# A change to a kernel

A Trainium2 kernel in raw Bass. Each change is traced through the code before it is run; then its result is given, and at the end why.

## The inputs

From the reference program:

~~~python
D_MODEL = 1024
BATCH = 1
SEQ = 512
DEPTH = 2
N_A_LAYERS = DEPTH // 2
N_B_LAYERS = DEPTH - N_A_LAYERS
D_FF = 4 * D_MODEL
NORM_EPS = 1e-6
NEG = -1e30
DIFF_HEAD_DIM = 64
DIFF_HEADS = D_MODEL // (2 * DIFF_HEAD_DIM)
Q_BLOCK = 128
REL_BUCKETS = 32
REL_MAX_DIST = 128
REL_HEADS = 2 * DIFF_HEADS
NSA_HEAD_DIM = 64
NSA_HEADS = D_MODEL // NSA_HEAD_DIM
NSA_KV_HEADS = 4
NSA_GROUP = NSA_HEADS // NSA_KV_HEADS
CMP_LEN = 32
CMP_STRIDE = 16
CMP_HIDDEN = 256
SLC_LEN = 64
SLC_TOPK = 16
SLC_FORCED_LOCAL = 2
FORCE_BONUS = 1e4
WINDOW = 512
NSA_Q_BLOCK = 32
NSA_IN_COLS = NSA_HEADS * NSA_HEAD_DIM + 3 * NSA_HEADS
KV_COLS = 6 * NSA_KV_HEADS * NSA_HEAD_DIM
DEPTH_2 = 1
D_MIX = D_MODEL
SSD_WIDTH = D_MIX // 2
SSD_HEAD_DIM = 64
SSD_HEADS = SSD_WIDTH // SSD_HEAD_DIM
SSD_GROUPS = 2
SSD_STATE = 128
SSD_CONV = 4
SSD_CHUNK = 128
ATTN_WIDTH = D_MIX // 4
ATTN_HEAD_DIM = 64
ATTN_HEADS = ATTN_WIDTH // ATTN_HEAD_DIM
ATTN_BLOCK = 128
CONV_KERNEL = 31
N_EXPERT_GROUPS = 4
def setup_inputs(seed=0):
    out = dict(first_inputs(seed))
    for name, value in second_inputs(seed + 1).items():
        if name != "x":
            out[name + "_2"] = value
    return out
def setup_inputs(seed=0):
    import zlib
    import numpy as np
    out = dict(_drawn_inputs(seed))
    spreads = {}
    factors = {'attn_norm': 4.241,
     'a_subln': 5.806,
     'kv_ada_b': 6.801,
     'kv_norm': 8.0,
     'cmp_pos': 4.323,
     'norm_mix_g_2': 5.763,
     'ssd_conv_b_2': 6.833,
     'ssd_d_2': 64.0,
     'ssd_norm_g_2': 8.0,
     'fox_f_bias_2': 48.872,
     'fox_norm_g_2': 8.0,
     'cm_conv_b_2': 8.0,
     'cm_ln_g_2': 8.0,
     'cm_ln_b_2': 8.0,
     'norm_ffn_g_2': 5.463,
     'b_router_group_2': 8.0,
     'b_router_expert_2': 8.0,
     'final_norm_g_2': 8.287}
    for name, (base, spread) in spreads.items():
        noise = np.random.default_rng([zlib.crc32(name.encode()), seed]).standard_normal(out[name].shape)
        drawn = base * np.exp(spread * noise) if base else spread * noise
        out[name] = __import__('jax').numpy.asarray(drawn.astype(out[name].dtype))
    for name, factor in factors.items():
        out[name] = (out[name] * factor).astype(out[name].dtype)
    return out
~~~

## The kernel

This version passes the check below. Parts that the changes do not touch are left out, as marked.

~~~python
import math
from contextlib import ExitStack
import numpy as np
import concourse.bass as bass
from concourse import mybir
F32 = mybir.dt.float32
I32 = mybir.dt.int32
U32 = mybir.dt.uint32
ACT = mybir.ActivationFunctionType
ALU = mybir.AluOpType
AX = mybir.AxisListType
P = 128
T = 512
NT = T // P
D = 1024
KT = D // P
CH = 4096
RING = 4
EPS = 1e-6
# ... lines 20 to 39 left out
STREAM = {}
def stream_plan():
    at = 0
# ... lines 43 to 49 left out
VEC = {}
def vec_plan():
    at = 0
# ... lines 53 to 67 left out
    at = 0
# ... lines 69 to 77 left out
    def __init__(self, eng, sem, base=0):
        self.eng, self.sem, self.base, self.n = eng, sem, base, 0
    def link(self, ins):
        self.n += 1
        ins.then_inc(self.sem, 1)
        self.eng.wait_ge(self.sem, self.base + self.n)
# ... lines 84 to 92 left out
    def sem(self, name):
        s = self.stack.enter_context(self.nc.semaphore(name))
        self.sems.append(s)
        return s
# ... lines 97 to 102 left out
    at, n = VEC[name]
    return m.vec[0:rows, at:at + n]
def con(m, name, rows=P):
    at, n = CON[name]
# ... lines 107 to 109 left out
def load_stream(m, sp, n0, n1):
    first, count = STREAM["nsa"]
# ... lines 112 to 132 left out
    at, n = STREAM[name]
# ... lines 134 to 142 left out
        last = pe.matmul(out[:, j:j + 1], acc[:, j * P:(j + 1) * P], m.ones[:, 0:1],
                         start=True, stop=True)
    return last
def phase_start(nc, m):
    at, n = STREAM["ada_a"]
    with Phase(nc) as ph:
        sem = ph.sem
        small, consts, xin, sig, chn, acc_ready, row_sum, mod_done, bias_mm, bias_sb, lamc, sqd, summed, rooted, inverse = (
# ... lines 151 to 154 left out
        acc = m.big[:, 0:1024].rearrange("p (b n) -> p b n", b=2)
        lamt = m.big[:, 11000:11000 + 256]
        with nc.Block(no_gpsimd_drain=True) as block:
# ... lines 158 to 185 left out
            def _(dve):
# ... lines 187 to 205 left out
                for i in range(n):
                    chunk, full, v = ring_chunk(m, at + i)
                    dve.wait_ge(full, v)
                    if i >= 2:
                        dve.wait_ge(row_sum, i - 1)
                    accumulate_ada(m, dve, c1, chunk, m.cact, acc[:, i % 2, :], 512).then_inc(acc_ready, 1)
                    dve.wait_ge(acc_ready, i + 1)
                    dve.sem_inc(m.free[(at + i) % RING], 1)
# ... lines 214 to 220 left out
                    if i == n - 1:
                        dve.wait_ge(rooted, 1)
# ... lines 223 to 229 left out
            def _(pe):
# ... lines 231 to 235 left out
                for i in range(n):
                    if i == 2:
                        for k in range(KT):
                            pe.wait_ge(sqd, k + 1)
                            for j in range(NT):
                                last = pe.matmul(m.ps[:, 3 + j, 0:1], m.hT[:, k, j * P:(j + 1) * P], m.ones[:, 0:1],
                                                 start=(k == 0), stop=(k == KT - 1))
                        last.then_inc(summed, 1)
# ... lines 244 to 246 left out
                    sum_rows(m, pe, acc[:, i % 2, :], m.ps[:, 1 + i % 2, 0:4], 4).then_inc(row_sum, 1)
                pe.wait_ge(inverse, 1)
                spread_rows(m, pe, m.ps[:, 7, :], m.st[:, 0:NT])
def inverse_rms_rows(m, pe_done, n, dve, c1, st, sums, width, asked, rooted):
    dve.wait_ge(pe_done, n)
    if len(sums.shape) > len(st.shape):
        c1.link(dve.tensor_reduce(st, sums, AX.X, ALU.add))
        sums = st
    dve.tensor_scalar(st, sums, 1.0 / width, EPS, ALU.mult, ALU.add).then_inc(asked, 1)
    dve.wait_ge(rooted, 1)
# ... lines 257 to 260 left out
def square_sums(m, pe, sq, out):
    for i in range(NT):
        last = pe.matmul(out[:, i:i + 1], sq[:, i * P:(i + 1) * P], m.ones[:, 0:1], start=True, stop=True)
    return last
class Squares:
    def __init__(self, m, first):
        self.acc = m.hT[:, first + 2, :]
        self.last = m.hT[:, first + 1, :]
        self.at = lambda j: self.acc if j == 0 else m.hT[:, first + j % 2, :]
def square_rows(m, act, sq, scale, j, freed, sqd, tile=None):
    f = j if tile is None else tile
    if j >= 3:
        act.wait_ge(freed, j - 2)
    if scale is None:
        act.activation(sq.at(j), m.xT[:, f, :], ACT.Square).then_inc(sqd, 1)
    else:
        act.activation(sq.at(j), m.xT[:, f, :], ACT.Square, scale=scale[:, f:f + 1]).then_inc(sqd, 1)
def add_squares(dve, sq, j, sqd, freed):
    dve.wait_ge(sqd, j + 1)
    if j >= 2:
        dve.wait_ge(freed, j - 1)
    dve.tensor_tensor(sq.acc, sq.acc, sq.at(j), ALU.add).then_inc(freed, 1)
def sum_squares(m, pe, out, parts):
    for i in range(NT):
        for j, (sq, factor) in enumerate(parts):
            ins = pe.matmul(out[:, i:i + 1], sq[:, i * P:(i + 1) * P], factor[:, 0:1], start=(j == 0),
                            stop=(j == len(parts) - 1))
    return ins
def spread_rows(m, pe, out, st):
    for i in range(NT):
        ins = pe.matmul(out[:, i * P:(i + 1) * P], st[:, i:i + 1].to_broadcast([P, P]), con(m, "ident"),
                        start=True, stop=True)
    return ins
def keep_busy(m, pe, bank, n):
    for _ in range(n):
        pe.matmul(m.ps[:, bank, 0:P], con(m, "ident"), con(m, "ident"), start=True, stop=True)
def scale_rows(m, dve, outs, scaled):
    for j, (_, out) in enumerate(outs):
        for k in range(KT):
            dve.scalar_tensor_tensor(out[:, k, :], m.xT[:, k, :], m.gain[:, 8 * j + k:8 * j + k + 1], m.ps[:, 7, :],
                                     ALU.mult, ALU.mult).then_inc(scaled, 1)
def shift_rows(act, outs, scaled, h_ok):
    for j, (shift, out) in enumerate(outs):
        for k in range(KT):
            act.wait_ge(scaled, KT * j + k + 1)
            act.activation(out[:, k, :], out[:, k, :], ACT.Identity, bias=shift[:, k:k + 1]).then_inc(h_ok, 1)
# ... lines 307 to 310 left out
def phase_diff(nc, m):
    at, _ = STREAM["diff"]
# ... lines 313 to 322 left out
    sq = take(9472, 1024).rearrange("p (s t) -> p s t", s=2)
    acc = take(13568, 1024).rearrange("p (s n) -> p s n", s=2)
    st = take(14592, 64)
# ... lines 326 to 335 left out
    with Phase(nc) as ph:
        sem = ph.sem
# ... lines 338 to 343 left out
        with nc.Block(no_gpsimd_drain=True) as block:
# ... lines 345 to 515 left out
            def _(dve):
# ... lines 517 to 521 left out
                def bias(h, i):
# ... lines 523 to 584 left out
def phase_residual(nc, m, name, actT, gate, gains, parts=(), silu=()):
    at, n = STREAM[name]
    sq = Squares(m, 0)
    with Phase(nc) as ph:
        sem = ph.sem
        mm, added, sqd, freed, summed, whole, rooted, inverse = (sem(x) for x in (
# ... lines 591 to 596 left out
        with nc.Block(no_gpsimd_drain=True) as block:
# ... lines 598 to 604 left out
            def _(pe):
                for c in range(2):
                    chunk, full, v = ring_chunk(m, at + c)
# ... lines 608 to 672 left out
def phase_mlp(nc, m, name1, name2, shift, gate, cvec, mod_out, mod_bias, width, gains, inner=None):
# ... lines 674 to 677 left out
    H = T // 2
    PRODUCTS = 7
    at, n = STREAM[name1]
    fills = name1 == "mlp1_b"
    def modulation(dve, n, j0, j1, o, done, total):
        slot = n % RING
# ... lines 684 to 692 left out
    t1, t2, t4 = (quad(oflat, 4 * H * j) for j in range(3))
    s1, s2 = (oflat[:, 3072 + 512 * j:3584 + 512 * j].rearrange("p (k f) -> p k f", k=4) for j in range(2))
    s4 = m.rs[:].rearrange("p (k f) -> p k f", k=4)
    p1, u2, u3, u4 = (m.tmp[:, 1024 + H * j:1024 + H * (j + 1)] for j in range(4))
    bank = dict(P1=0, P6=1, P5=2, P7=3, P2=4, P4=5, P3=6)
    b11, b12, b21, b22 = m.hT[:, 0:4, 0:H], m.hT[:, 0:4, H:T], m.hT[:, 4:8, 0:H], m.hT[:, 4:8, H:T]
    pairs = [(c, q) for c in range(1, 8) for q in range(2)]
    def chunk1(c):
        return (at + 2 * c) % RING, 16 * ((at + 2 * c) // RING + 1)
# ... lines 702 to 705 left out
    with Phase(nc) as ph:
        sem = ph.sem
        mm, relu, cond_in, cond_ok, mod_done, chn, zeroed, hs, h_ok = (sem(s) for s in (
            "mm", "relu", "cond_in", "cond_ok", "mod_done", "chn", "zeroed", "hs", "h_ok"))
        prod, t_ok, t3_ok, s12_ok, s3_ok, s4_ok, p1_ok, u2_ok, u3_ok, u4_ok, c11, c12, c21, c22, flat = (sem(s) for s in (
# ... lines 711 to 713 left out
        with nc.Block(no_gpsimd_drain=True) as block:
# ... lines 715 to 727 left out
            def _(pe):
                def product(name, a, b):
                    out = m.ps[:, bank[name], 0:H]
                    for k in range(4):
                        ins = pe.matmul(out, a[:, k, :], b[:, k, :], start=(k == 0), stop=(k == 3))
                    ins.then_inc(prod, 1)
# ... lines 734 to 737 left out
                chunk, full, v = ring_chunk(m, at)
                pe.wait_ge(full, v)
                w = chunk.rearrange("p (k n) -> p k n", k=8)
# ... lines 741 to 748 left out
                pe.sem_inc(m.free[at % RING], 1)
                pe.wait_ge(t_ok, 1)
                pe.wait_ge(relu, 4)
                pe.wait_ge(cond_ok, 1)
                for i, (c, q) in enumerate(pairs):
                    if q == 0:
                        pe.wait_ge(m.full[chunk1(c)[0]], chunk1(c)[1])
                    a11, a12, a21, a22 = quarters(c, q)
# ... lines 757 to 762 stand in the diff
                    product("P6", s2, t2)
                    if i:
                        pe.wait_ge(u4_ok, i)
                        pe.wait_ge(c22, i)
                    product("P5", s1, t1)
                    if i:
                        pe.wait_ge(u3_ok, i)
                    pe.wait_ge(s3_ok, i + 1)
                    pe.wait_ge(t3_ok, 1)
                    product("P7", a21, b12)
                    if i:
                        pe.wait_ge(c11, i)
                    product("P2", a12, b21)
                    if i:
                        pe.wait_ge(c21, i)
                    product("P4", a22, t4)
                    if i:
# ... lines 780 to 788 stand in the diff
                    part = hid[:, f, h * H:(h + 1) * H]
                    act.activation(part, part, ACT.Relu).then_inc(flat, 1)
                    act.wait_ge(flat, n)
                    act.activation(part, part, ACT.Square)
                shift_rows(act, outs, hs, h_ok)
                act.wait_ge(cond_in, 1)
# ... lines 795 to 800 left out
                for i, (c, q) in enumerate(pairs):
                    f, g = 4 * c + q, 4 * c + 2 + q
                    act.wait_ge(prod, PRODUCTS * i + 1)
                    if i:
                        act.wait_ge(c11, i)
                    act.activation(p1, m.ps[:, bank["P1"], 0:H], ACT.Copy).then_inc(p1_ok, 1)
# ... lines 807 to 815 left out
            def _(dve):
                c1 = Chain(dve, chn)
                def sums_a(c, q):
                    a11, a12, a21, a22 = quarters(c, q)
                    if q == 0:
                        dve.wait_ge(m.full[chunk1(c)[0]], chunk1(c)[1])
                    c1.link(dve.tensor_tensor(s1, a21, a22, ALU.add))
                    dve.tensor_tensor(s2, s1, a11, ALU.subtract).then_inc(s12_ok, 1)
                    dve.tensor_tensor(a21, a11, a21, ALU.subtract).then_inc(s3_ok, 1)
                def sums_b(c, q, i):
                    dve.wait_ge(s12_ok, i + 1)
                    dve.tensor_tensor(s4, quarters(c, q)[1], s2, ALU.subtract).then_inc(s4_ok, 1)
# ... lines 828 to 833 left out
                dve.tensor_tensor(t4, b21, t2, ALU.subtract).then_inc(t_ok, 1)
                sums_a(*pairs[0])
                sums_b(*pairs[0], 0)
# ... lines 837 to 840 left out
                dve.tensor_tensor(b12, b22, b12, ALU.subtract).then_inc(t3_ok, 1)
                for i, (c, q) in enumerate(pairs):
                    f, g = 4 * c + q, 4 * c + 2 + q
                    ps = lambda name: m.ps[:, bank[name], 0:H]
                    done = PRODUCTS * i
                    dve.wait_ge(p1_ok, i + 1)
                    dve.wait_ge(prod, done + 2)
                    dve.tensor_tensor(u2, p1, ps("P6"), ALU.add).then_inc(u2_ok, 1)
                    dve.wait_ge(u2_ok, i + 1)
                    dve.wait_ge(prod, done + 3)
                    dve.tensor_tensor(u4, u2, ps("P5"), ALU.add).then_inc(u4_ok, 1)
                    dve.wait_ge(prod, done + 4)
                    dve.tensor_tensor(u3, u2, ps("P7"), ALU.add).then_inc(u3_ok, 1)
                    dve.wait_ge(u3_ok, i + 1)
                    dve.tensor_tensor(hid[:, g, H:T], u3, ps("P5"), ALU.add).then_inc(c22, 1)
                    if i + 1 < len(pairs):
                        sums_a(*pairs[i + 1])
                    dve.wait_ge(prod, done + 5)
                    dve.tensor_tensor(hid[:, f, 0:H], p1, ps("P2"), ALU.add).then_inc(c11, 1)
                    ada(c, 2 * q, 2 * q + 1)
                    dve.wait_ge(prod, done + 6)
                    dve.tensor_tensor(hid[:, g, 0:H], u3, ps("P4"), ALU.add).then_inc(c21, 1)
                    dve.wait_ge(prod, done + 7)
                    dve.wait_ge(u4_ok, i + 1)
                    dve.tensor_tensor(hid[:, f, H:T], u4, ps("P3"), ALU.add).then_inc(c12, 1)
                    if i + 1 < len(pairs):
                        sums_b(*pairs[i + 1], i + 1)
                    ada(c, 2 * q + 1, 2 * q + 2)
                dve.wait_ge(mod_done, 8 * tiles)
                dve.tensor_tensor(mod_out[:, 0:8 * tiles], mod_out[:, 0:8 * tiles], mod_bias[:, 0:8 * tiles], ALU.add)
    at2, n2 = STREAM[name2]
    sq1, sq2 = Squares(m, 0), Squares(m, 3)
    steps = [(half, c, k) for half in range(2) for c in range(4) for k in range(4)]
    order = [4 * half + j for half in range(2) for j in (2, 3, 0, 1)]
# ... lines 875 to 880 stand in the diff
        w = m.ring[:, chunk2(half, c)[0], :].rearrange("p (k n) -> p k n", k=8)
        return w[:, k, 0:256], w[:, 4 + k, 0:256], w[:, k, 256:512], w[:, 4 + k, 256:512]
    def row_quarters(c, k):
        return hid[:, 8 * c + k, 0:H], hid[:, 8 * c + k, H:T], hid[:, 8 * c + 4 + k, 0:H], hid[:, 8 * c + 4 + k, H:T]
    def sums_of(s):
        return [oflat[:, 1536 * (s % 2) + 256 * j:1536 * (s % 2) + 256 * (j + 1)] for j in range(6)]
    with Phase(nc) as ph:
        sem = ph.sem
# ... lines 889 to 894 stand in the diff
        with nc.Block(no_gpsimd_drain=True) as block:
            @block.sync
            def _(sp):
# ... lines 898 to 982 stand in the diff
                c1 = Chain(dve, chn)
                def sums(s):
                    half, c, k = steps[s]
                    a11, a12, a21, a22 = weight_quarters(half, c, k)
                    b11, b12, b21, b22 = row_quarters(c, k)
                    s1, s2, s4, t1, t2, t4 = sums_of(s)
# ... lines 989 to 995 stand in the diff
                    if half == 0:
                        c1.link(dve.tensor_tensor(t1, b12, b11, ALU.subtract))
                        dve.tensor_tensor(t2, b22, t1, ALU.subtract).then_inc(st12_ok, 1)
                        dve.tensor_tensor(a21, a11, a21, ALU.subtract).then_inc(chn, 1)
                        c1.n += 1
                        dve.tensor_tensor(b12, b22, b12, ALU.subtract).then_inc(st3_ok, 1)
                    else:
                        c1.link(dve.tensor_tensor(t2, b11, b12, ALU.add))
                        dve.tensor_tensor(t1, b22, t2, ALU.subtract).then_inc(st12_ok, 1)
                        dve.tensor_tensor(a21, a11, a21, ALU.subtract).then_inc(st3_ok, 1)
                    dve.wait_ge(st12_ok, s + 1)
                    c1.link(dve.tensor_tensor(s4, a12, s2, ALU.subtract))
                    dve.tensor_tensor(t4, b21, t2, ALU.subtract).then_inc(st4_ok, 1)
                def joined(f, h):
                    for q in range(2):
                        x = m.xT[:, f + q, h * H:(h + 1) * H]
                        ins = dve.scalar_tensor_tensor(x, cres[:, q * H:(q + 1) * H], gate[:, f + q:f + q + 1], x, ALU.mult, ALU.add)
                        c1.n += 1
                        ins.then_inc(chn, 1)
                        if f % 4 == 2 and h == 0 or f % 4 == 0 and h == 1:
                            dve.wait_ge(chn, c1.n)
                            dve.sem_inc(added, 1)
# ... lines 1018 to 1055 stand in the diff
                        sums(s + 1)
                    i = 4 * half + c
# ... lines 1058 to 1067 stand in the diff
                    g = m.gain[:, 8 * j:8 * j + 8]
                    ins = dve.scalar_tensor_tensor(g, scale, 1.0, gain, ALU.add, ALU.mult)
# ... lines 1070 to 1081 stand in the diff
                    dve.wait_ge(rooted, 2)
                    dve.reciprocal(m.st[:, NT:2 * NT], m.st[:, NT:2 * NT])
def phase_cmp(nc, m):
    at, _ = STREAM["cmp"]
    b = m.big
    hkv = m.hkv
# ... lines 1088 to 1091 left out
    with Phase(nc) as ph:
        sem = ph.sem
        kv, split, posd, fc, zeroed, act1, kc, vc, gl, done, hs, h_ok = (sem(s) for s in (
            "kv", "split", "posd", "fc", "zeroed", "act1", "kc", "vc", "gl", "done", "hs", "h_ok"))
# ... lines 1096 to 1103 left out
        with nc.Block(no_gpsimd_drain=True) as block:
# ... lines 1105 to 1113 left out
            def _(pe):
                chunk, full, v = ring_chunk(m, at)
                pe.wait_ge(full, v)
                keep_busy(m, pe, 5, 7)
                w = chunk.rearrange("p (k n) -> p k n", k=8)
# ... lines 1119 to 1132 left out
                pe.sem_inc(m.free[at % RING], 1)
                pe.wait_ge(split, 16)
                for s in range(2):
                    chunk, full, v = ring_chunk(m, at + 1 + s)
                    pe.wait_ge(full, v)
# ... lines 1138 to 1145 left out
                    pe.sem_inc(m.free[(at + 1 + s) % RING], 1)
# ... lines 1147 to 1193 left out
def phase_nsa(nc, m):
    at, _ = STREAM["nsa"]
# ... lines 1196 to 1204 left out
    slot = lambda j: m.ring[:, (at + j) % RING, 1024:1024 + 2560].rearrange("p (h n) -> p h n", h=2)
# ... lines 1206 to 1226 left out
    with Phase(nc) as ph:
        sem = ph.sem
# ... lines 1229 to 1235 left out
        with nc.Block(no_gpsimd_drain=True) as block:
# ... lines 1237 to 1438 left out
            def _(dve):
# ... lines 1440 to 1445 left out
                def bias(n, which):
# ... lines 1447 to 1459 left out
                def scale(n):
# ... lines 1461 to 1514 left out
    at = 0
# ... lines 1516 to 1523 left out
    at, n = MIX[name]
    return m.big[:, at:at + n]
def phase_mix(nc, m):
    at, _ = STREAM["mix"]
# ... lines 1528 to 1574 left out
    steps = [(g, c) for g in range(2) for c in range(NT)]
    early = lambda n: sum(1 for g, c in steps[:n + 1] if c < NT - 1)
    late = lambda n: sum(1 for g, c in steps[:n + 1] if c)
    with Phase(nc) as ph:
        sem = ph.sem
# ... lines 1580 to 1583 left out
        xt, rb, er_ok, msk, dexp, xd, bt, btc, cbt, cpr, mready, yd, st, stn, fin = (sem(s) for s in (
            "xt", "rb", "er_ok", "msk", "dexp", "xd", "bt", "btc", "cbt", "cpr", "mready", "yd", "st", "stn", "fin"))
        nbs, nbc, score, biased, fexp, inv, scaled, tr, tr_a, tr_d, pv, o_sb = (sem(s) for s in (
            "nbs", "nbc", "score", "biased", "fexp", "inv", "scaled", "tr", "tr_a", "tr_d", "pv", "o_sb"))
        tz, zd, zo, mean_in, cent, sqd, paired, stat, rooted = (sem(s) for s in (
# ... lines 1589 to 1593 left out
        with nc.Block(no_gpsimd_drain=True) as block:
# ... lines 1595 to 1602 left out
            def _(pe):
                def piece(n, k0, k1):
                    c, j = n // 4 + 1, n % 4
                    chunk, full, val = ring_chunk(m, at + c)
# ... lines 1607 to 1649 left out
                def products(n):
                    g, c = steps[n]
                    cols = slice(c * P, (c + 1) * P)
                    pe.matmul(m.ps[:, 6, 0:P], xbc[:, 4 + g, cols], xbc[:, 6 + g, cols], start=True, stop=True).then_inc(cbt, 1)
                def outputs(n):
                    g, c = steps[n]
                    pe.wait_ge(mready, n + 1)
                    if n == 0:
                        pe.wait_ge(ev_a, 10)
                    if n == NT:
                        pe.wait_ge(fin, 2)
                    if c:
                        pe.wait_ge(cpr, late(n))
                        pe.wait_ge(stn, early(n - 1))
                    for r2 in range(2):
                        for part in range(2 if c else 1):
                            for r in (2 * r2, 2 * r2 + 1):
                                o = 64 * (r % 2)
                                lhs = prev[:, g, r * HD:(r + 1) * HD] if part else xdt[:, n % 2, r * HD:(r + 1) * HD]
                                rhs = hn(er[:, n % 2, :])[:, r, :] if part else hn(dm[:, n % 2, :])[:, r, :]
                                last = pe.matmul(m.ps[o:o + 64, 2 + r2, c * P:(c + 1) * P], lhs, rhs,
                                                 start=(part == 0), stop=(part == 1 or c == 0))
                    last.then_inc(yd, 1)
# ... lines 1673 to 1726 left out
                chunk, full, val = ring_chunk(m, at)
# ... lines 1728 to 1916 left out
            def _(dve):
# ... lines 1918 to 1975 left out
                def bias(n, which):
# ... lines 1977 to 1984 left out
                def scale(n):
# ... lines 1986 to 2134 left out
def phase_route(nc, m):
    rows = m.big[:, 8192:12288].rearrange("p (i n) -> p i n", i=NT)
    s = m.tmp
    at = [0]
# ... lines 2139 to 2153 left out
    first = take(NT)
# ... lines 2155 to 2170 left out
    with Phase(nc) as ph:
        sem = ph.sem
# ... lines 2173 to 2179 left out
        with nc.Block(no_gpsimd_drain=True) as block:
            @block.tensor
            def _(pe):
# ... lines 2183 to 2203 left out
                whole = both.rearrange("p i n -> p (i n)")
# ... lines 2205 to 2259 left out
            def _(dve):
# ... lines 2261 to 2265 left out
                bias = m.vec[:, VEC["b_rg"][0]:VEC["b_rg"][0] + 36]
# ... lines 2267 to 2347 left out
                slot = sc[:, 6:8, :].rearrange("p j i -> p (j i)")
# ... lines 2349 to 2389 left out
def phase_experts(nc, m):
# ... lines 2391 to 2400 left out
    last = BLOCKS - 1
    yrows = [bufs[j].rearrange("p (i n) -> p i n", i=NT) for j in range(2)]
    with Phase(nc) as ph:
        sem = ph.sem
# ... lines 2405 to 2413 left out
        with nc.Block(no_gpsimd_drain=True) as block:
# ... lines 2415 to 2446 left out
            def _(pe):
                def product(kind, t, outs, left, k, width):
                    own = weights(kind, t)
                    for c, out in enumerate(outs):
                        for h, i in enumerate(own):
                            a, z = (0, P) if len(own) == 1 else (64 * h, 64 * h + 64)
                            ins = pe.matmul(out[a:z, :], left[:, k * P + a:k * P + z],
                                            bufs[i % WBUF][:, k * width + c * 512:k * width + (c + 1) * 512],
                                            start=(k == 0), stop=(k == (KT if width == 512 else 4) - 1))
                    return ins
# ... lines 2457 to 2500 left out
                for h, done in enumerate((ya, yb)):
                    pe.wait_ge(done, BLOCKS)
# ... lines 2503 to 2506 left out
            def _(act):
# ... lines 2508 to 2516 left out
                act.sem_inc(xa, 1)
# ... lines 2518 to 2527 left out
                tail.squares(act, joined, 0)
            @block.vector
            def _(dve):
# ... lines 2531 to 2534 left out
                def product(t):
                    s = t % 2
                    dve.wait_ge(u_ok, t + 1)
                    dve.wait_ge(sil, t + 1)
                    dve.tensor_tensor(hid[:, s, :], hid[:, s, :], m.ps[:, 3 + 2 * s, :], ALU.mult).then_inc(hid_ok, 1)
                def tile_turned(t):
                    if 1 <= t <= KT:
                        dve.wait_ge(turned, t)
                        dve.tensor_copy(m.xT[:, t - 1, :], m.ps[:, 1, :]).then_inc(kept, 1)
                def rows_out(t):
                    s = t % 2
                    dve.wait_ge(dn, t + 1)
                    if 2 <= t:
                        dve.wait_ge(yo[s], 16 * (t // 2))
                    for h, done in enumerate((ya, yb)):
                        dve.scalar_tensor_tensor(y[:, s, h * 512:(h + 1) * 512], m.ps[:, 6 + h, :],
                                                 m.wt[:, PLACES[t]:PLACES[t] + 1], gate_rows(m)[:, h * 512:(h + 1) * 512],
                                                 ALU.mult, ALU.mult).then_inc(done, 1)
                dve.sem_inc(xd, 1)
                product(0)
# ... lines 2555 to 2559 left out
                for t in range(last - 1):
                    product(t + 1)
                    tile_turned(t)
                    if t + 2 < last:
                        x_half(t + 2)
                    rows_out(t)
# ... lines 2566 to 2577 stand in the diff
                        add_rows(m, dve, i, h).then_inc(joined, 1)
                        if h and i:
                            tail.scaled(dve, i - 1, 0)
                tail.scaled(dve, NT - 1, 0)
def gathered_rows(m):
    return m.big[:, 8192:10240].rearrange("p (s n) -> p s n", s=2)
# ... lines 2584 to 2586 left out
def gate_rows(m):
    at = CON["tri_ones"][0]
    return m.con[:, at:at + D]
def final_gain(m):
    return m.big[:, 8192 + D * ((BLOCKS - 2) % 2):8192 + D * ((BLOCKS - 2) % 2) + D]
def token_rows(m, i):
    return m.xT[:, :, i * P:(i + 1) * P]
def add_rows(m, dve, i, h):
    own = m.xT[:, 4 * h:4 * h + 4, i * P:(i + 1) * P]
    return dve.tensor_tensor(own, own, m.ps[:, 2 * i + h, :].rearrange("p (k q) -> p k q", k=4), ALU.add)
class FinalNorm:
    def __init__(self, m, sem):
        self.m = m
        self.squared, self.rooted, self.inverse, self.ready = (sem(x) for x in ("squared", "rooted", "inverse", "ready"))
        self.out = m.ring[:, (N_STREAM + 1) % RING, :].rearrange("p (i n) -> p i n", i=NT)
    def root_table(self, act):
        act.activation(self.m.st[:, 4:5], self.m.st[:, 4:5], ACT.Sqrt)
    def squares(self, act, joined, before):
        m = self.m
        for i in range(NT):
            act.wait_ge(joined, before + NT + i + 1)
            act.activation(m.tmp[:, D:2 * D].rearrange("p (k q) -> p k q", k=KT), token_rows(m, i), ACT.Square,
                           accum_out=m.st[:, i:i + 1]).then_inc(self.squared, 1)
            act.wait_ge(self.squared, i + 1)
            act.activation(m.st[:, i:i + 1], m.st[:, i:i + 1], ACT.Sqrt, bias=m.eps[:, 0:1], scale=1.0 / D
                           ).then_inc(self.rooted, 1)
    def scaled(self, dve, i, again):
        m = self.m
        dve.wait_ge(self.rooted, i + 1)
# ... lines 2616 to 2633 left out
        sem = ph.sem
# ... lines 2635 to 2739 left out
def build(nc, A, out=None, upto=99, debug=None):
# ... lines 2741 to 2744 left out
    m.d_xt = nc.dram_tensor("token_rows", (T, D), F32).ap()
# ... lines 2746 to 2751 left out
    with ExitStack() as ctx:
        sb = lambda name, shape, dt=F32: ctx.enter_context(nc.sbuf_tensor(name, shape, dt))
        m.xT = sb("xT", [P, KT, T])
# ... lines 2755 to 2757 left out
        m.tmp = sb("tmp", [P, 2048])
# ... lines 2759 to 2761 left out
        m.ones = sb("ones", [P, P])
        m.eps = sb("eps", [P, P])
        m.eps2 = sb("eps2", [P, 1])
# ... lines 2765 to 2778 left out
        m.xin = [ctx.enter_context(nc.semaphore(f"xin{j}")) for j in range(2)]
# ... lines 2780 to 2787 left out
        m.order = sb("order", [P, EXPERTS], I32)
# ... lines 2789 to 2791 left out
        m.st = sb("st", [P, 32])
# ... lines 2793 to 2797 left out
        m.ps = ctx.enter_context(nc.psum_tensor("ps", [P, 8, 512], F32))
        m.full = [ctx.enter_context(nc.semaphore(f"full{i}")) for i in range(RING)]
        m.free = [ctx.enter_context(nc.semaphore(f"free{i}")) for i in range(RING)]
        steps = [
# ... lines 2802 to 2882 left out
        at, n = VEC[name]
# ... lines 2884 to 2920 left out
        at, n = CON[name]
# ... lines 2922 to 2933 left out
    half = BUCKETS // 2
# ... lines 2935 to 2969 left out
~~~

## The check

Each version is built for the chip and then run in the instruction-level simulator with its race detector on. The run must end, and the outputs must be finite and agree with the reference within bounds. A version can fail by a data race, a semaphore race, a deadlock, NaN or inf, wrong values, a read of memory that it has not written, or a refusal by the build. The simulator fills memory that was never written with NaN and refuses most reads of bytes that still belong to an earlier tile.

## Change 1, to the kernel above

~~~diff
--- before.py
+++ after.py
@@ -757,6 +757,9 @@
                     if i:
                         pe.wait_ge(p1_ok, i)
                     product("P1", a11, b11)
+                    if i and q == 0:
+                        pe.wait_ge(prod, PRODUCTS * i)
+                        pe.sem_inc(m.free[chunk1(c - 1)[0]], 1)
                     pe.wait_ge(s12_ok, i + 1)
                     if i:
                         pe.wait_ge(u2_ok, i)
@@ -780,9 +783,8 @@
                         pe.wait_ge(c12, i)
                     pe.wait_ge(s4_ok, i + 1)
                     product("P3", s4, b22)
-                    if q == 1:
-                        pe.wait_ge(prod, PRODUCTS * (i + 1))
-                        pe.sem_inc(m.free[chunk1(c)[0]], 1)
+                pe.wait_ge(prod, PRODUCTS * len(pairs))
+                pe.sem_inc(m.free[chunk1(7)[0]], 1)
             @block.scalar
             def _(act):
                 def squared(f, h, n):
@@ -875,6 +877,7 @@
     flat_h = m.hT[:].rearrange("p k t -> p (k t)")
     v1, v2, v3, v4 = oflat[:, 3072:3584], oflat[:, 3584:4096], flat_h[:, 3072:3584], flat_h[:, 3584:4096]
     cres = m.rs[:]
+    inner2 = m.tmp[:, 1024:1032]
     def chunk2(half, c):
         return (at2 + 2 * (4 * half + c)) % RING, 16 * ((at2 + 2 * (4 * half + c)) // RING + 1)
     def weight_quarters(half, c, k):
@@ -889,6 +892,7 @@
         added, mod_done, chn, sqd, freed, sqd2, freed2, summed, whole, rooted, inverse = (
             sem(s) for s in ("added", "mod_done", "chn", "sqd", "freed", "sqd2",
                              "freed2", "summed", "whole", "rooted", "inverse"))
+        summed2 = sem("summed2")
         prod, st12_ok, st3_ok, st4_ok, p1_ok, u2_ok, u4_ok, u3_ok, c22_ok, c11_ok, c21_ok, c12_ok, scaled = (
             sem(s) for s in ("prod", "st12_ok", "st3_ok", "st4_ok", "p1_ok", "u2_ok", "u4_ok", "u3_ok", "c22_ok", "c11_ok",
                              "c21_ok", "c12_ok", "scaled"))
@@ -898,85 +902,92 @@
                 prefetch(m, sp, name2)
             @block.tensor
             def _(pe):
-                for s, (half, c, k) in enumerate(steps):
+                def products(s, names):
+                    half, c, k = steps[s]
                     first, final = c == 0 and k == 0, c == 3 and k == 3
-                    def product(name, a, b):
+                    a11, a12, a21, a22 = weight_quarters(half, c, k)
+                    b11, b12, b21, b22 = row_quarters(c, k)
+                    s1, s2, s4, t1, t2, t4 = sums_of(s)
+                    of = dict(P1=(a11, b11), P2=(a12, b21), P3=(s4, b22), P4=(a22, t4), P5=(s1, t1), P6=(s2, t2), P7=(a21, b12))
+                    for name in names:
+                        if name == "P6":
+                            pe.wait_ge(st12_ok, s + 1)
+                        if name == "P7":
+                            pe.wait_ge(st3_ok, s + 1)
+                        if name == "P4":
+                            pe.wait_ge(st4_ok, s + 1)
+                        if first and half:
+                            for taken in dict(P1=[p1_ok], P6=[u2_ok], P5=[u4_ok, c22_ok], P7=[u3_ok], P2=[c11_ok], P4=[c21_ok],
+                                              P3=[c12_ok])[name]:
+                                pe.wait_ge(taken, 1)
+                        a, b = of[name]
                         for q in range(2):
                             ins = pe.matmul(m.ps[:, bank[name], q * H:(q + 1) * H], a[:, q * P:(q + 1) * P], b,
                                             start=(first and q == 0), stop=(final and q == 1))
                         ins.then_inc(prod, 1)
-                    slot, v = chunk2(half, c)
+                def released(chunk):
+                    pe.wait_ge(prod, PRODUCTS * 4 * (chunk + 1))
+                    pe.sem_inc(m.free[chunk2(chunk // 4, chunk % 4)[0]], 1)
+                pe.wait_ge(m.full[chunk2(0, 0)[0]], chunk2(0, 0)[1])
+                for s in (0, 1):
+                    products(s, ["P1", "P2"])
+                for s in (0, 1):
+                    products(s, ["P6", "P5", "P7", "P4", "P3"])
+                for s in range(2, len(steps) - 2):
+                    half, c, k = steps[s]
                     if k == 0:
-                        pe.wait_ge(m.full[slot], v)
-                    a11, a12, a21, a22 = weight_quarters(half, c, k)
-                    b11, b12, b21, b22 = row_quarters(c, k)
-                    s1, s2, s4, t1, t2, t4 = sums_of(s)
-                    if first and half:
-                        pe.wait_ge(p1_ok, 1)
-                    product("P1", a11, b11)
-                    if s == 0:
-                        product("P2", a12, b21)
-                    if first and half:
-                        pe.wait_ge(u2_ok, 1)
-                    pe.wait_ge(st12_ok, s + 1)
-                    product("P6", s2, t2)
-                    if first and half:
-                        pe.wait_ge(u4_ok, 1)
-                        pe.wait_ge(c22_ok, 1)
-                    product("P5", s1, t1)
-                    if first and half:
-                        pe.wait_ge(u3_ok, 1)
-                    pe.wait_ge(st3_ok, s + 1)
-                    product("P7", a21, b12)
-                    if first and half:
-                        pe.wait_ge(c11_ok, 1)
-                    if s:
-                        product("P2", a12, b21)
-                    if first and half:
-                        pe.wait_ge(c21_ok, 1)
-                    pe.wait_ge(st4_ok, s + 1)
-                    product("P4", a22, t4)
-                    if first and half:
-                        pe.wait_ge(c12_ok, 1)
-                    product("P3", s4, b22)
-                    if k == 3:
-                        pe.wait_ge(prod, PRODUCTS * (s + 1))
-                        pe.sem_inc(m.free[slot], 1)
-                pe.wait_ge(added, 6)
-                pe.wait_ge(freed, 6)
-                if inner is None:
-                    sum_squares(m, pe, m.ps[:, 1, 0:NT], [(sq1.acc, m.ones)])
-                    pe.wait_ge(sqd, 8)
-                    sum_squares(m, pe, m.ps[:, 1, NT:2 * NT], [(sq1.last, m.ones)]).then_inc(summed, 1)
-                else:
-                    pe.wait_ge(freed2, 6)
-                    sum_squares(m, pe, m.ps[:, 1, 0:NT], [(sq2.acc, m.ones), (sq1.acc, m.eps)])
-                    sum_squares(m, pe, m.ps[:, 2, 0:NT], [(sq1.acc, m.ones)])
-                    pe.wait_ge(sqd, 8)
-                    pe.wait_ge(sqd2, 8)
-                    sum_squares(m, pe, m.ps[:, 1, NT:2 * NT], [(sq2.last, m.ones), (sq1.last, m.eps)]).then_inc(summed, 1)
-                    sum_squares(m, pe, m.ps[:, 2, NT:2 * NT], [(sq1.last, m.ones)]).then_inc(summed, 1)
-                keep_busy(m, pe, 3, 3)
+                        pe.wait_ge(m.full[chunk2(half, c)[0]], chunk2(half, c)[1])
+                    products(s, ["P1"])
+                    if k == 0:
+                        released(s // 4 - 1)
+                    products(s, ["P6", "P5", "P7", "P2", "P4", "P3"])
+                for name in ("P1", "P6", "P5", "P7", "P2", "P4", "P3"):
+                    for s in (len(steps) - 2, len(steps) - 1):
+                        products(s, [name])
+                def token_sums(out, sq, start, stop):
+                    for i in range(NT):
+                        ins = pe.matmul(out[:, i:i + 1], sq[:, i * P:(i + 1) * P], m.ones[:, 0:1],
+                                        start=(start and i == 0), stop=(stop and i == NT - 1))
+                    return ins
+                pe.wait_ge(u4_ok, 2)
+                pe.wait_ge(freed, 3)
+                token_sums(m.ps[:, 1, 0:NT], sq1.acc, True, False)
+                if inner is not None:
+                    pe.wait_ge(c22_ok, 2)
+                    pe.wait_ge(freed2, 3)
+                    token_sums(m.ps[:, 2, 0:NT], sq2.acc, True, False)
+                released(7)
+                keep_busy(m, pe, 7, 4)
+                for j in range(4, 8):
+                    pe.wait_ge(sqd, j + 1)
+                    token_sums(m.ps[:, 1, 0:NT], sq1.at(j), False, j == 7).then_inc(summed, 1)
+                    if inner is not None:
+                        pe.wait_ge(sqd2, j + 1)
+                        token_sums(m.ps[:, 2, 0:NT], sq2.at(j), False, j == 7).then_inc(summed2, 1)
+                keep_busy(m, pe, 7, 3)
                 pe.wait_ge(inverse, 1)
                 spread_rows(m, pe, m.ps[:, 7, :], m.st[:, 0:NT])
             @block.scalar
             def _(act):
                 for half in range(2):
-                    act.wait_ge(prod, PRODUCTS * (16 * half + 15) + 1)
+                    act.wait_ge(prod, PRODUCTS * 30 + 2 if half else PRODUCTS * 15 + 1)
                     if half:
                         act.wait_ge(c21_ok, 1)
                     act.activation(v1, m.ps[:, bank["P1"], :], ACT.Copy).then_inc(p1_ok, 1)
                     for j in range(4 * half, 4 * half + 4):
                         act.wait_ge(added, j + 1)
-                        if inner is not None:
+                        if j >= 6:
+                            act.wait_ge(summed, j - 5)
+                        if inner is not None and j < 6:
                             square_rows(m, act, sq2, inner, j, freed2, sqd2, order[j])
                         square_rows(m, act, sq1, None, j, freed, sqd, order[j])
-                act.wait_ge(whole, 1)
-                bias = m.eps[:, 0:1] if inner is None else m.eps2[:]
-                act.activation(m.st[:, 0:NT], m.st[:, 0:NT], ACT.Sqrt, bias=bias, scale=1.0 / D).then_inc(rooted, 1)
-                if inner is not None:
-                    act.wait_ge(whole, 2)
-                    act.activation(m.st[:, NT:2 * NT], m.st[:, NT:2 * NT], ACT.Sqrt, bias=m.eps[:, 0:1], scale=1.0 / D
+                if inner is None:
+                    act.wait_ge(summed, 4)
+                    act.activation(m.st[:, 0:NT], m.ps[:, 1, 0:NT], ACT.Sqrt, bias=m.eps[:, 0:1], scale=1.0 / D).then_inc(rooted, 1)
+                else:
+                    act.wait_ge(whole, 1)
+                    act.activation(m.st[:, 0:NT], m.st[:, 0:NT], ACT.Sqrt, bias=m.eps2[:], scale=1.0 / D).then_inc(rooted, 1)
+                    act.activation(m.st[:, NT:2 * NT], m.ps[:, 1, 0:NT], ACT.Sqrt, bias=m.eps[:, 0:1], scale=1.0 / D
                                    ).then_inc(rooted, 1)
             @block.vector
             def _(dve):
@@ -989,7 +1000,7 @@
                     if k == 0:
                         dve.wait_ge(m.full[chunk2(half, c)[0]], chunk2(half, c)[1])
                     if s >= 2:
-                        dve.wait_ge(prod, PRODUCTS * (s - 1))
+                        dve.wait_ge(prod, PRODUCTS * (s - 1) + (2 if s == 2 else 0))
                     c1.link(dve.tensor_tensor(s1, a21, a22, ALU.add))
                     dve.tensor_tensor(s2, s1, a11, ALU.subtract).then_inc(chn, 1)
                     c1.n += 1
@@ -1018,38 +1029,39 @@
                     dve.wait_ge(chn, c1.n)
                 def outputs(half):
                     ps = lambda name: m.ps[:, bank[name], :]
-                    done = PRODUCTS * (16 * half + 15)
+                    done = (lambda n: PRODUCTS * 15 + n) if half == 0 else (lambda n: PRODUCTS * 30 + 2 * n)
                     f = 4 * half
                     dve.wait_ge(p1_ok, half + 1)
-                    dve.wait_ge(prod, done + 2)
+                    dve.wait_ge(prod, done(2))
                     dve.tensor_tensor(v2, v1, ps("P6"), ALU.add).then_inc(u2_ok, 1)
                     dve.wait_ge(u2_ok, half + 1)
-                    dve.wait_ge(prod, done + 3)
+                    dve.wait_ge(prod, done(3))
                     dve.tensor_tensor(v4, v2, ps("P5"), ALU.add).then_inc(u4_ok, 1)
-                    dve.wait_ge(prod, done + 4)
+                    dve.wait_ge(prod, done(4))
                     dve.tensor_tensor(v3, v2, ps("P7"), ALU.add).then_inc(u3_ok, 1)
                     dve.wait_ge(u3_ok, half + 1)
                     dve.tensor_tensor(cres, v3, ps("P5"), ALU.add).then_inc(c22_ok, 1)
                     dve.wait_ge(c22_ok, half + 1)
                     joined(f + 2, 1)
-                    dve.wait_ge(prod, done + 5)
+                    dve.wait_ge(prod, done(5))
                     dve.tensor_tensor(cres, v1, ps("P2"), ALU.add).then_inc(c11_ok, 1)
                     dve.wait_ge(c11_ok, half + 1)
                     joined(f, 0)
-                    dve.wait_ge(prod, done + 6)
+                    dve.wait_ge(prod, done(6))
                     dve.tensor_tensor(cres, v3, ps("P4"), ALU.add).then_inc(c21_ok, 1)
                     dve.wait_ge(c21_ok, half + 1)
                     joined(f + 2, 0)
-                    dve.wait_ge(prod, done + 7)
+                    dve.wait_ge(prod, done(7))
                     dve.wait_ge(u4_ok, half + 1)
                     dve.tensor_tensor(cres, v4, ps("P3"), ALU.add).then_inc(c12_ok, 1)
                     dve.wait_ge(c12_ok, half + 1)
                     joined(f, 1)
                 def squares(j):
-                    if 1 <= j <= 6:
-                        add_squares(dve, sq1, j, sqd, freed)
-                        if inner is not None:
-                            add_squares(dve, sq2, j, sqd2, freed2)
+                    add_squares(dve, sq1, j, sqd, freed)
+                    if inner is not None:
+                        add_squares(dve, sq2, j, sqd2, freed2)
+                if inner is not None:
+                    c1.link(dve.tensor_tensor(inner2, inner, inner, ALU.mult))
                 sums(0)
                 for s, (half, c, k) in enumerate(steps):
                     if s + 1 < len(steps):
@@ -1058,10 +1070,15 @@
                     modulation(dve, at2 + 2 * i + 1, k, k + 1, tiles * (8 + i), mod_done, tiles * (i + 1))
                     if half and c == 0 and k < 3:
                         squares(k + 1)
-                    if c == 3 and k == 3:
-                        outputs(half)
-                for j in range(4, 7):
-                    squares(j)
+                    if s == 15:
+                        outputs(0)
+                outputs(1)
+                if inner is not None:
+                    for j in (6, 7):
+                        f = order[j]
+                        dve.wait_ge(summed2, j - 5)
+                        dve.scalar_tensor_tensor(sq2.at(j), m.xT[:, f, :], inner2[:, f:f + 1], m.xT[:, f, :], ALU.mult, ALU.mult
+                                                 ).then_inc(sqd2, 1)
                 o, z = 8 * tiles, 16 * tiles
                 c1.link(dve.tensor_tensor(mod_out[:, o:z], mod_out[:, o:z], mod_bias[:, o:z], ALU.add))
                 for j, (gain, scale) in enumerate(gains):
@@ -1070,12 +1087,11 @@
                     if inner is not None:
                         c1.link(ins)
                         dve.tensor_tensor(g, g, inner, ALU.mult)
-                halves = lambda b: m.ps[:, b, 0:2 * NT].rearrange("p (j i) -> p i j", j=2)
-                dve.wait_ge(summed, 1)
-                dve.tensor_reduce(m.st[:, 0:NT], halves(1), AX.X, ALU.add).then_inc(whole, 1)
                 if inner is not None:
-                    dve.wait_ge(summed, 2)
-                    dve.tensor_reduce(m.st[:, NT:2 * NT], halves(2), AX.X, ALU.add).then_inc(whole, 1)
+                    dve.wait_ge(summed, 4)
+                    dve.wait_ge(summed2, 4)
+                    c1.link(dve.tensor_scalar(m.st[:, 0:NT], m.ps[:, 1, 0:NT], EPS, None, ALU.mult))
+                    dve.tensor_tensor(m.st[:, 0:NT], m.st[:, 0:NT], m.ps[:, 2, 0:NT], ALU.add).then_inc(whole, 1)
                 dve.wait_ge(rooted, 1)
                 dve.reciprocal(m.st[:, 0:NT], m.st[:, 0:NT]).then_inc(inverse, 1)
                 if inner is not None:
@@ -2566,12 +2582,13 @@
                 rows_out(last - 1)
                 x_half(last)
                 product(last)
-                for i in range(NT):
+                for n in range(2 * NT):
+                    if n == 5:
+                        rows_out(last)
+                    i, j = divmod(n, 2)
                     dve.wait_ge(yin[i], 32)
-                    for j in range(2):
-                        c1.link(dve.tensor_tensor(token_rows(m, i), token_rows(m, i), yrows[j][:, i, :].rearrange(
-                            "p (k q) -> p k q", k=KT), ALU.add))
-                rows_out(last)
+                    c1.link(dve.tensor_tensor(token_rows(m, i), token_rows(m, i), yrows[j][:, i, :].rearrange(
+                        "p (k q) -> p k q", k=KT), ALU.add))
                 for h in range(2):
                     for i in range(NT):
                         dve.wait_ge(loose, NT * h + i + 1)
~~~

### Trace

1. Hunks in order.
- mlp1 PE: ring slot of chunk c-1 is freed after P1 of the next chunk; chunk 7 is freed after the loop.
- New `inner2 = m.tmp[:, 1024:1032]`.
- New semaphore `summed2`.
- mlp2 PE: `products`, `released`, reordered products in banks 0 to 6, `token_sums` in banks 1 and 2, `keep_busy` in bank 7.
- mlp2 ACT: new `prod` counts, waits on `summed`, sq2 only for j < 6, the roots with `m.eps` read bank 1.
- mlp2 DVE: `sums(2)` threshold, `done(n)` as a function, adds only for j = 1..3, sq2 squares 6 and 7 made here, `whole` formed from banks 1 and 2.
- Experts DVE: `rows_out(last)` moves to n == 5 among the eight row additions.

2. mlp1 release. At i=2 (c=2, q=0) PE issues P1, waits `prod >= 14`, frees chunk 1's slot. Count 14 covers all products of i=0,1, and these consumed s1, s2, s4 and the rewritten a21, so the DVE reads of that chunk are over too. At i=12 it waits 84 and frees chunk 6; after the loop it waits 98 = 7*14 and frees chunk 7. Could the later release starve a load? Chunk 3 needs chunk 1's slot, which is freed inside c=2, while chunk 2 uses the slot of chunk 0, freed by `pe.sem_inc(m.free[at % RING], 1)`. No cycle.

3. mlp2 products, first trips. `prod` goes s0 P1, P2 = 1, 2; s1 P1, P2 = 3, 4; s0's other five = 5..9; s1's = 10..14. `sums(2)` overwrites buffer 0 after `7*(1)+2 = 9`, the last of step 0. `sums(3)` waits 14. P1 and P2 read a11, b11, a12, b21, none of which `sums` rewrites, so issuing them early is sound.

4. Middle trips. s=4: `released(0)` waits 28, the end of step 3. s=28: `released(6)` waits 196. s=16: P1 waits `p1_ok`, P6 `u2_ok`, P5 `u4_ok` and `c22_ok`, P7 `u3_ok`, then c11, c21, c12; each bank is drained before its `start`. For half 0, step 15 still runs P1, P6, P5, P7, P2, P4, P3, so 105+n in `done` names the right product.

5. Last trips. After step 29 `prod` is 210. The pairs give P1 = 212, P6 = 214, P5 = 216, P7 = 218, P2 = 220, P4 = 222, P3 = 224. `210 + 2*n` for n = 2..7 agrees, and ACT's `PRODUCTS * 30 + 2` is 212. `sums(31)` waits 210 and is issued at s=30 before `outputs(1)`, so `st12_ok >= 32` can be met. `released(7)` waits 224, the total.

6. Bank reuse. Is bank 1 still being read when `token_sums` starts there? It held P6, read by u2; `pe.wait_ge(u4_ok, 2)` follows u2 through DVE's own wait on `u2_ok`. Bank 2 held P5, last read by c22, covered by `c22_ok >= 2`. Only column 0 has `start`, clearing the bank's bits; the Trainium skill's PSUM page says a matmul without it overwrites where the bit is clear and adds where set. Columns 1..3 first overwrite, later passes add. Bank 7 is outside the `bank` dictionary.

7. Square buffers. `sq.at(j)` for j = 1..7 is slot 1, 0, 1, 0, 1, 0, 1 of hT from `first`. DVE folds j = 1, 2, 3 into acc, each incrementing `freed`. PE consumes j = 4..7 directly. Who guards the overwrite at j=6? ACT has the new `act.wait_ge(summed, j - 5)`: 1 for j=6, 2 for j=7, which is met by the PE sums of j=4 and 5. As protection of the buffer this is enough.

8. But ACT then calls `square_rows(m, act, sq1, None, j, freed, sqd, order[j])`, which is not edited by any hunk. Its body says:
`if j >= 3: act.wait_ge(freed, j - 2)`.
- j=3 waits 1, j=4 waits 2, j=5 waits 3.
- j=6 waits 4, j=7 waits 5.

Who increments `freed`? Only `add_squares`, through `.then_inc(freed, 1)`. It is called by `squares`, whose only remaining call is `if half and c == 0 and k < 3: squares(k + 1)`, giving j = 1, 2, 3. The removed lines are `for j in range(4, 7): squares(j)`, which supplied counts 4, 5, 6. PE's `token_sums` increments `summed` and `summed2`, not `freed`. The final value of `freed` is 3.

9. Can a left-out line raise it? `freed` is a semaphore of this Phase; the PE and ACT bodies of mlp2 stand whole in the diff, and the DVE body is printed between the hunks or in them. The sync block holds only the prefetch, of name2. Nothing else receives `freed`. So ACT stops at j=6 with `freed >= 4` unmet.

10. What hangs with it. PE at j=6 waits `sqd >= 7`, while ACT has produced six squares. `summed` stays at 2, so ACT's root never runs. DVE with inner set completes its own sq2 squares as far as `summed2` permits, then waits `summed >= 4`; with inner None it waits `rooted >= 1`. All three stay blocked, whichever variant of the phase is run. Excluding sq2 at j >= 6 spares `freed2` the same wait but not `freed`.

11. Remaining places. Arithmetic of the root: `EPS*S1 + S2` with eps2, and S1 with eps, equals the removed sums with `m.eps` factors. DVE's tensor_scalar takes one PSUM input and its add takes one PSUM input, both legal. `inner2` is linked through c1 before use; whether left-out scratch shares tmp 1024:1032 is not shown. In experts, `rows_out(last)` uses banks 6 and 7 and its own waits; the reorder touches different data from the token rows, and it comes in a later phase.

12. Weighing. The counts for products and releases, as well as the bank handovers, close. The unmet `freed` count is met on every schedule, in the first mlp2 phase, after the products are done. The possible scratch overlap of `inner2` is only unverified. The forecast is a hang with ACT waiting for a fourth increment of `freed` that no instruction makes.

Verdict before the run: it deadlocks (chance of passing: 3 in 100).

### Result

The version deadlocked.

~~~text
DeadlockException: Deadlock detected!
simulate(): machine quiescent with 42 timeline(s) still parked — deadlock:
  core 0 I-4320: parked on SemWait { wait: SyncWait { sync_type: semaphore, id: 207, ant_name: Some("sqd"), wait_mode: sem_ge_imm, wait_value: Some(7), wait_reg: None }, receive_overhead_ns: 29 }
  core 0 I-4362: parked on SemWait { wait: SyncWait { sync_type: semaphore, id: 208, ant_name: Some("freed"), wait_mode: sem_ge_imm, wait_value: Some(4), wait_reg: None }, receive_overhead_ns: 8 }
  core 0 I-4928: parked on SemWait { wait: SyncWait { sync_type: semaphore, id: 213, ant_name: Some("rooted"), wait_mode: sem_ge_imm, wait_value: Some(1), wait_reg: None }, receive_overhead_ns: 7 }
[cut]
~~~

## Trying a fix

Steps 8 to 10 found it: I-4362 is ACT waiting for `freed` 4, I-4320 PE for `sqd` 7, and I-4928, likely DVE, for `rooted` 1; the rest is cut. Squares 6 and 7 need `summed` as their only guard; DVE's `sqd2` increments are also put behind ACT's six.

~~~diff
--- before.py
+++ after.py
@@ -979,5 +979,7 @@
                         if j >= 6:
                             act.wait_ge(summed, j - 5)
-                        if inner is not None and j < 6:
+                            act.activation(sq1.at(j), m.xT[:, order[j], :], ACT.Square).then_inc(sqd, 1)
+                            continue
+                        if inner is not None:
                             square_rows(m, act, sq2, inner, j, freed2, sqd2, order[j])
                         square_rows(m, act, sq1, None, j, freed, sqd, order[j])
@@ -1078,4 +1080,5 @@
                         f = order[j]
                         dve.wait_ge(summed2, j - 5)
+                        dve.wait_ge(sqd2, j)
                         dve.scalar_tensor_tensor(sq2.at(j), m.xT[:, f, :], inner2[:, f:f + 1], m.xT[:, f, :], ALU.mult, ALU.mult
                                                  ).then_inc(sqd2, 1)
~~~

Squares 6 and 7 now wait only for `summed` 1 and 2, so `sqd` reaches 8. DVE could otherwise add to `sqd2` after `summed2` 1 while ACT's sixth square is pending; waiting for `sqd2` 6 and 7 orders its increments behind that square without a cycle. The hidden risks are `inner2` sharing scratch with a left-out line, bank 7, and the reordered expert rows. They look smaller than the closed counts. Chance of passing: 82 in 100.

The patched version passed the check.

The pass confirms that the edits cure the `freed` hang; the patched version was not run on a chip. "now wait only for `summed` 1 and 2" is false: `act.wait_ge(added, j + 1)` stays. No run tested `dve.wait_ge(sqd2, j)` alone. At j = 6 it orders DVE's increment behind ACT's six; at j = 7 `summed2` 2 already does, so that second wait, which also counts DVE's own increment from j = 6, is not needed.

## Why change 1 failed

The deciding rule comes from the code: a wait for at least a count needs increments that add up to its value. Before the change the removed loop over `squares(j)` supplied them, and its adds freed the slots. A chip would be harmed too: the Trainium skill's page on debugging hangs lists unsatisfiable semaphore waits as a usual cause.

The trace in hindsight. Step 8 decided it, step 9 closed the chance of another incrementer, and step 10 foresaw the parked waits, with `rooted` for the variant without `inner`. Recounted: 9 and 14 for `sums(2)` and `sums(3)`, 212 to 224 for the last pairs, and 14, 84 and 98 for the first MLP releases all hold. The patched version keeps these releases, bank handovers and the experts reorder, so the check accepted them together. In the simulator the pass also showed no fault from the doubt in step 11 over `m.tmp[:, 1024:1032]`; the left-out lines are still not shown. The trace did not weigh the order that the try adds: `summed2` 1 does not order DVE's first `sqd2` increment behind ACT's sixth, but PE has by then waited for `sqd` 6, which ACT raises after its sixth `sqd2` square, so PE's wait for 6 could not pass early.

To carry over. When a change moves some iterations of a consumer to another engine or drops their increments, list every wait on that semaphore, including those inside unedited helpers, and compare the largest value waited for with the increments left. A new guard added beside the call does not retire the old wait inside it.
